# Moving half of the per-layer-embedding projection ahead of the second feed-forward, sharing residual adds with GpSimd, and trimming start-up work

A Trainium2 kernel in raw Bass, reviewed for correctness before it was run.

## The reference

~~~python
import jax, jax.numpy as jnp
from jax import lax
import numpy as np
import math
D_MODEL = 1024
BATCH = 1
SEQ = 256
DEPTH = 1
CHUNK = 64
N_META = 16
Q_BLOCK = 128
HEAD_DIM = 64
N_HEADS_FOX = 8
N_HEADS_SB = 8
WIDTH_FOX = N_HEADS_FOX * HEAD_DIM
WIDTH_SB = N_HEADS_SB * HEAD_DIM
D_FF = 2816
CONV_WIDTH = 3
EPS = 1e-6
SPLIT_SIZES = (WIDTH_FOX, WIDTH_FOX, WIDTH_FOX, N_HEADS_FOX,
               WIDTH_SB, WIDTH_SB, WIDTH_SB, D_MODEL, D_MODEL)
PROJ_WIDTH = sum(SPLIT_SIZES)
SPLIT_POINTS = tuple(sum(SPLIT_SIZES[:i + 1]) for i in range(len(SPLIT_SIZES) - 1))
def rms_norm(x, g):
    xf = x.astype(jnp.float32)
    y = xf * lax.rsqrt(jnp.mean(xf * xf, axis=-1, keepdims=True) + EPS)
    return (y * g.astype(jnp.float32)).astype(x.dtype)
def _split_heads(t, n_heads):
    b, l, _ = t.shape
    return t.reshape(b, l, n_heads, HEAD_DIM).transpose(0, 2, 1, 3)
def _merge_heads(t):
    b, h, l, d = t.shape
    return t.transpose(0, 2, 1, 3).reshape(b, l, h * d)
def forgetting_attention(q, k, v, log_f):
    seq_len = q.shape[2]
    scale = HEAD_DIM ** -0.5
    c = jnp.cumsum(log_f, axis=-1)
    outs = []
    for start in range(0, seq_len, Q_BLOCK):
        end = min(start + Q_BLOCK, seq_len)
        s = jnp.einsum('bhqd,bhkd->bhqk', q[:, :, start:end], k[:, :, :end],
                       preferred_element_type=jnp.float32) * scale
        s = s + c[:, :, start:end, None] - c[:, :, None, :end]
        t_pos = jnp.arange(start, end)[:, None]
        s_pos = jnp.arange(end)[None, :]
        s = jnp.where(s_pos <= t_pos, s, -jnp.inf)
        p = jax.nn.softmax(s, axis=-1)
        outs.append(jnp.einsum('bhqk,bhkd->bhqd', p.astype(v.dtype), v[:, :, :end]))
    return jnp.concatenate(outs, axis=2)
def stick_breaking_attention(q, k, v):
    seq_len = q.shape[2]
    scale = HEAD_DIM ** -0.5
    outs = []
    for start in range(0, seq_len, Q_BLOCK):
        end = min(start + Q_BLOCK, seq_len)
        z = jnp.einsum('bhqd,bhkd->bhqk', q[:, :, start:end], k[:, :, :end],
                       preferred_element_type=jnp.float32) * scale
        t_pos = jnp.arange(start, end)[:, None]
        s_pos = jnp.arange(end)[None, :]
        causal = s_pos < t_pos
        log_keep = jnp.where(causal, jax.nn.log_sigmoid(-z), 0.0)
        later = lax.cumsum(log_keep, axis=3, reverse=True) - log_keep
        a = jnp.where(causal, jnp.exp(jax.nn.log_sigmoid(z) + later), 0.0)
        outs.append(jnp.einsum('bhqk,bhkd->bhqd', a.astype(v.dtype), v[:, :, :end]))
    return jnp.concatenate(outs, axis=2)
def causal_depthwise_conv(u, w, b):
    seq_len = u.shape[1]
    up = jnp.pad(u, ((0, 0), (CONV_WIDTH - 1, 0), (0, 0)))
    out = b.astype(u.dtype)
    for i in range(CONV_WIDTH):
        out = out + w[i] * up[:, i:i + seq_len]
    return out
def first_inputs(seed: int = 0) -> dict:
    key = jax.random.key(seed)
    ks = jax.random.split(key, 13)
    x = jax.random.normal(ks[0], (BATCH, SEQ, D_MODEL), jnp.float32)
    meta_tokens = jax.random.normal(ks[1], (N_META, D_MODEL), jnp.float32)
    norm_gains = 1.0 + 0.05 * jax.random.normal(ks[2], (DEPTH, 4, D_MODEL), jnp.float32)
    w_in = jax.random.normal(ks[3], (DEPTH, D_MODEL, PROJ_WIDTH), jnp.float32) * D_MODEL ** -0.5
    b_forget = jax.random.uniform(ks[4], (DEPTH, N_HEADS_FOX), jnp.float32, minval=1.0, maxval=6.0)
    w_o_fox = jax.random.normal(ks[5], (DEPTH, WIDTH_FOX, D_MODEL), jnp.float32) * WIDTH_FOX ** -0.5
    w_o_sb = jax.random.normal(ks[6], (DEPTH, WIDTH_SB, D_MODEL), jnp.float32) * WIDTH_SB ** -0.5
    w_out = jax.random.normal(ks[7], (DEPTH, D_MODEL, D_MODEL), jnp.float32) * D_MODEL ** -0.5
    w_up = jax.random.normal(ks[8], (DEPTH, D_MODEL, 2 * D_FF), jnp.float32) * D_MODEL ** -0.5
    conv_w = jax.random.normal(ks[9], (DEPTH, CONV_WIDTH, 2 * D_FF), jnp.float32) * CONV_WIDTH ** -0.5
    conv_b = 0.02 * jax.random.normal(ks[10], (DEPTH, 2 * D_FF), jnp.float32)
    w_down = jax.random.normal(ks[11], (DEPTH, D_FF, D_MODEL), jnp.float32) * D_FF ** -0.5
    return {"x": x, "meta_tokens": meta_tokens, "norm_gains": norm_gains, "w_in": w_in,
            "b_forget": b_forget, "w_o_fox": w_o_fox, "w_o_sb": w_o_sb, "w_out": w_out,
            "w_up": w_up, "conv_w": conv_w, "conv_b": conv_b, "w_down": w_down}
def first_block(x, meta_tokens, norm_gains, w_in, b_forget, w_o_fox, w_o_sb, w_out,
              w_up, conv_w, conv_b, w_down):
    batch = x.shape[0]
    meta = jnp.broadcast_to(meta_tokens[None].astype(x.dtype), (batch, N_META, D_MODEL))
    h = jnp.concatenate([meta, x], axis=1)
    for layer in range(DEPTH):
        xn = rms_norm(h, norm_gains[layer, 0])
        proj = xn @ w_in[layer]
        q_a, k_a, v_a, f_a, q_b, k_b, v_b, g_a, g_b = jnp.split(proj, SPLIT_POINTS, axis=-1)
        log_f = jax.nn.log_sigmoid((f_a + b_forget[layer]).astype(jnp.float32))
        o_a = forgetting_attention(_split_heads(q_a, N_HEADS_FOX), _split_heads(k_a, N_HEADS_FOX),
                                   _split_heads(v_a, N_HEADS_FOX), log_f.transpose(0, 2, 1))
        o_b = stick_breaking_attention(_split_heads(q_b, N_HEADS_SB), _split_heads(k_b, N_HEADS_SB),
                                       _split_heads(v_b, N_HEADS_SB))
        y_a = _merge_heads(o_a) @ w_o_fox[layer]
        y_b = _merge_heads(o_b) @ w_o_sb[layer]
        mixed = (jax.nn.sigmoid(g_a) * y_a + jax.nn.sigmoid(g_b) * y_b) @ w_out[layer]
        h = h + rms_norm(mixed, norm_gains[layer, 1])
        xn = rms_norm(h, norm_gains[layer, 2])
        u = causal_depthwise_conv(xn @ w_up[layer], conv_w[layer], conv_b[layer])
        u_gate, u_val = jnp.split(u, 2, axis=-1)
        ffn = (jax.nn.gelu(u_gate, approximate=True) * u_val) @ w_down[layer]
        h = h + rms_norm(ffn, norm_gains[layer, 3])
    return h[:, N_META:]
PLE_DIM = 256
N_DIFF_HEADS = 8
DIFF_HEAD_DIM = 64
DIFF_V_DIM = 2 * DIFF_HEAD_DIM
N_RET_HEADS = 4
RET_KEY_DIM = 128
RET_VAL_DIM = 2 * RET_KEY_DIM
D_FF_2 = 4 * D_MODEL
RET_CHUNK = 128
DIFF_QK_W = N_DIFF_HEADS * 2 * DIFF_HEAD_DIM
DIFF_V_W = N_DIFF_HEADS * DIFF_V_DIM
RET_QK_W = N_RET_HEADS * RET_KEY_DIM
RET_V_W = N_RET_HEADS * RET_VAL_DIM
IN_SPLITS = (DIFF_QK_W, DIFF_QK_W, DIFF_V_W,
             RET_QK_W, RET_QK_W, RET_V_W, RET_V_W,
             D_MODEL, D_MODEL)
D_IN = sum(IN_SPLITS)
def rms_norm_2(x, g):
    xf = x.astype(jnp.float32)
    y = xf * lax.rsqrt(jnp.mean(xf * xf, axis=-1, keepdims=True) + EPS)
    return (y * g.astype(jnp.float32)).astype(x.dtype)
def alibi_slopes(n_heads):
    return 2.0 ** (-8.0 * jnp.arange(1, n_heads + 1, dtype=jnp.float32) / n_heads)
def diff_attention(q, k, v, lam):
    B, S, H, _, d = q.shape
    e = v.shape[-1]
    n_blocks = S // Q_BLOCK
    scale = d ** -0.5
    kpos = jnp.arange(S)
    slopes = alibi_slopes(H)[:, None, None, None]
    def block(i):
        start = i * Q_BLOCK
        qb = lax.dynamic_slice_in_dim(q, start, Q_BLOCK, axis=1)
        s = jnp.einsum('bqhcd,bkhcd->bhcqk', qb, k).astype(jnp.float32) * scale
        qpos = start + jnp.arange(Q_BLOCK)
        dist = (qpos[:, None] - kpos[None, :]).astype(jnp.float32)
        logits = jnp.where(dist >= 0, s - slopes * dist, -jnp.inf)
        probs = jax.nn.softmax(logits, axis=-1)
        a = probs[:, :, 0] - lam * probs[:, :, 1]
        return jnp.einsum('bhqk,bkhe->bqhe', a.astype(v.dtype), v)
    out = lax.map(block, jnp.arange(n_blocks))
    return out.transpose(1, 0, 2, 3, 4).reshape(B, S, H, e)
def retention(q, k, v):
    B, S, H, dk = q.shape
    dv = v.shape[-1]
    C = RET_CHUNK
    n_chunks = S // C
    dt = q.dtype
    log_gamma = jnp.log(1.0 - 2.0 ** (-5.0 - jnp.arange(H, dtype=jnp.float32)))
    pos = jnp.arange(C, dtype=jnp.float32)
    rel = pos[:, None] - pos[None, :]
    decay_intra = jnp.where(rel >= 0, jnp.exp(log_gamma[:, None, None] * rel), 0.0).astype(dt)
    q_decay = jnp.exp(log_gamma[None, :] * (pos[:, None] + 1.0)).astype(dt)
    k_decay = jnp.exp(log_gamma[:, None] * (C - 1.0 - pos[None, :])).astype(dt)
    chunk_decay = jnp.exp(log_gamma * C).astype(dt)
    k = k * (dk ** -0.5)
    to_chunks = lambda t: t.reshape(B, n_chunks, C, H, t.shape[-1]).transpose(1, 0, 2, 3, 4)
    qc, kc, vc = to_chunks(q), to_chunks(k), to_chunks(v)
    def step(R, inp):
        qi, ki, vi = inp
        s = jnp.einsum('bnhk,bmhk->bhnm', qi, ki) * decay_intra
        intra = jnp.einsum('bhnm,bmhv->bnhv', s, vi)
        cross = jnp.einsum('bnhk,bhkv->bnhv', qi, R) * q_decay[None, :, :, None]
        R_new = R * chunk_decay[None, :, None, None] + jnp.einsum('bmhk,bmhv,hm->bhkv', ki, vi, k_decay)
        return R_new, intra + cross
    R0 = jnp.zeros((B, H, dk, dv), dt)
    _, out = lax.scan(step, R0, (qc, kc, vc))
    return out.transpose(1, 0, 2, 3, 4).reshape(B, S, H, dv)
def second_inputs(seed: int = 0) -> dict:
    key = jax.random.key(seed)
    ks = jax.random.split(key, 24)
    f32 = jnp.float32
    nrm = lambda k, shape, s: (jax.random.normal(k, shape, f32) * s)
    gain = lambda k, shape: 1.0 + 0.02 * jax.random.normal(k, shape, f32)
    L = DEPTH
    return {
        "x": nrm(ks[0], (BATCH, SEQ, D_MODEL), 1.0),
        "p": nrm(ks[1], (DEPTH, BATCH, SEQ, PLE_DIM), 1.0),
        "g_mix": gain(ks[2], (L, D_MODEL)),
        "w_in": nrm(ks[3], (L, D_MODEL, D_IN), D_MODEL ** -0.5),
        "lam_q1": nrm(ks[4], (L, DIFF_HEAD_DIM), 0.1),
        "lam_k1": nrm(ks[5], (L, DIFF_HEAD_DIM), 0.1),
        "lam_q2": nrm(ks[6], (L, DIFF_HEAD_DIM), 0.1),
        "lam_k2": nrm(ks[7], (L, DIFF_HEAD_DIM), 0.1),
        "g_diff_sub": gain(ks[8], (L, DIFF_V_DIM)),
        "g_ret_sub": gain(ks[9], (L, N_RET_HEADS, RET_VAL_DIM)),
        "w_branch_diff": nrm(ks[10], (L, DIFF_V_W, D_MODEL), DIFF_V_W ** -0.5),
        "w_branch_ret": nrm(ks[11], (L, RET_V_W, D_MODEL), RET_V_W ** -0.5),
        "w_out": nrm(ks[12], (L, D_MODEL, D_MODEL), D_MODEL ** -0.5),
        "g_mlp": gain(ks[13], (L, D_MODEL)),
        "w_ff1": nrm(ks[14], (L, D_MODEL, D_FF_2), D_MODEL ** -0.5),
        "w_ff2": nrm(ks[15], (L, D_FF_2, D_MODEL), D_FF_2 ** -0.5),
        "g_ple": gain(ks[16], (L, D_MODEL)),
        "w_ple_gate": nrm(ks[17], (L, D_MODEL, D_MODEL), D_MODEL ** -0.5),
        "w_ple": nrm(ks[18], (L, PLE_DIM, D_MODEL), PLE_DIM ** -0.5),
        "g_final": gain(ks[19], (D_MODEL,)),
    }
def second_block(x, p, g_mix, w_in, lam_q1, lam_k1, lam_q2, lam_k2, g_diff_sub, g_ret_sub,
              w_branch_diff, w_branch_ret, w_out, g_mlp, w_ff1, w_ff2, g_ple, w_ple_gate,
              w_ple, g_final):
    B, S, _ = x.shape
    split_idx = list(np.cumsum(IN_SPLITS)[:-1])
    for i in range(DEPTH):
        h = rms_norm_2(x, g_mix[i])
        proj = h @ w_in[i]
        qa, ka, va, qr, kr, vr, gr, gate_a, gate_r = jnp.split(proj, split_idx, axis=-1)
        lam_init = 0.8 - 0.6 * math.exp(-0.3 * i)
        lam = (jnp.exp(jnp.sum(lam_q1[i] * lam_k1[i]).astype(jnp.float32))
               - jnp.exp(jnp.sum(lam_q2[i] * lam_k2[i]).astype(jnp.float32)) + lam_init)
        qa = qa.reshape(B, S, N_DIFF_HEADS, 2, DIFF_HEAD_DIM)
        ka = ka.reshape(B, S, N_DIFF_HEADS, 2, DIFF_HEAD_DIM)
        va = va.reshape(B, S, N_DIFF_HEADS, DIFF_V_DIM)
        ya = diff_attention(qa, ka, va, lam)
        ya = (rms_norm_2(ya, g_diff_sub[i]) * (1.0 - lam_init)).reshape(B, S, DIFF_V_W)
        qr = qr.reshape(B, S, N_RET_HEADS, RET_KEY_DIM)
        kr = kr.reshape(B, S, N_RET_HEADS, RET_KEY_DIM)
        vr = vr.reshape(B, S, N_RET_HEADS, RET_VAL_DIM)
        yr = rms_norm_2(retention(qr, kr, vr), g_ret_sub[i]).reshape(B, S, RET_V_W)
        yr = jax.nn.silu(gr) * yr
        mixed = (jax.nn.sigmoid(gate_a) * (ya @ w_branch_diff[i])
                 + jax.nn.sigmoid(gate_r) * (yr @ w_branch_ret[i]))
        x = x + mixed @ w_out[i]
        h2 = rms_norm_2(x, g_mlp[i])
        x = x + jnp.square(jax.nn.relu(h2 @ w_ff1[i])) @ w_ff2[i]
        gate_p = jax.nn.sigmoid(rms_norm_2(x, g_ple[i]) @ w_ple_gate[i])
        x = x + gate_p * (p[i] @ w_ple[i])
    return rms_norm_2(x, g_final)
def setup_inputs(seed=0):
    out = dict(first_inputs(seed))
    for name, value in second_inputs(seed + 1).items():
        if name != "x":
            out[name + "_2"] = value
    return out
def reference(
    x, meta_tokens, norm_gains, w_in, b_forget, w_o_fox, w_o_sb, w_out, w_up, conv_w, conv_b,
    w_down, p_2, g_mix_2, w_in_2, lam_q1_2, lam_k1_2, lam_q2_2, lam_k2_2, g_diff_sub_2,
    g_ret_sub_2, w_branch_diff_2, w_branch_ret_2, w_out_2, g_mlp_2, w_ff1_2, w_ff2_2, g_ple_2,
    w_ple_gate_2, w_ple_2, g_final_2,
):
    x = first_block(
        x, meta_tokens, norm_gains, w_in, b_forget, w_o_fox, w_o_sb, w_out, w_up, conv_w,
        conv_b, w_down,
    )
    return second_block(
        x, p_2, g_mix_2, w_in_2, lam_q1_2, lam_k1_2, lam_q2_2, lam_k2_2, g_diff_sub_2,
        g_ret_sub_2, w_branch_diff_2, w_branch_ret_2, w_out_2, g_mlp_2, w_ff1_2, w_ff2_2,
        g_ple_2, w_ple_gate_2, w_ple_2, g_final_2,
    )
_drawn_inputs = setup_inputs
def setup_inputs(seed=0):
    import zlib
    import numpy as np
    out = dict(_drawn_inputs(seed))
    spreads = {}
    factors = {'conv_b': 3.039,
     'g_mix_2': 5.298,
     'lam_q1_2': 200.0,
     'lam_k1_2': 5.993,
     'lam_q2_2': 40.84,
     'lam_k2_2': 23.877,
     'g_diff_sub_2': 190.3,
     'g_ret_sub_2': 37.996,
     'g_mlp_2': 13.837,
     'g_ple_2': 200.0,
     'w_ple_gate_2': 31.568,
     'p_2': 8.0,
     'w_ple_2': 8.0}
    for name, (base, spread) in spreads.items():
        noise = np.random.default_rng([zlib.crc32(name.encode()), seed]).standard_normal(out[name].shape)
        drawn = base * np.exp(spread * noise) if base else spread * noise
        out[name] = __import__('jax').numpy.asarray(drawn.astype(out[name].dtype))
    for name, factor in factors.items():
        out[name] = (out[name] * factor).astype(out[name].dtype)
    return out
~~~

## The kernel before

This version passed the check below.

Parts that the change does not touch are left out, as marked.

~~~python
from contextlib import ExitStack
import numpy as np
import concourse.bass as bass
from concourse import mybir
P = 128
F32 = mybir.dt.float32
F32R = mybir.dt.float32r
ALU = mybir.AluOpType
ACT = mybir.ActivationFunctionType
AX = mybir.AxisListType
EXP_SET = "natural_log_exp_and_others"
SIG_SET = "sigmoid_and_others"
GELU_SET = "gelu_apprx_tanh_and_others"
NM = 16
L = 272
T0 = 14
LQ = L - T0
S = 256
KT = 8
FF1 = 22
FF2 = 32
EPS = 1e-6
NEG = -3.0e38
BIG = 2.0 ** 108
LAG1, LAG2 = 1, 2
WARM = 10
N_BLOCKS = (8 + 4) + (8 + 4) + 1 + 16 + 8 + 8 + 3 * FF1 + (16 + 8) + (8 + 8) + 8 + 16 + 16 + 8 + 2 * FF2 + 2 + 8
class Queue:
    def __init__(self, engine, sem):
        self.e, self.sem, self.n, self.seen = engine, sem, 0, {}
    def wait(self, *tokens):
        for sem, value in tokens:
            if self.seen.get(sem.name, 0) < value:
                self.seen[sem.name] = value
                self.e.wait_ge(sem, value)
    def do(self, fn, *tokens, signal=True):
        self.wait(*tokens)
        if not signal:
            fn(self.e)
            return None
        self.n += 1
        fn(self.e).then_inc(self.sem, 1)
        return (self.sem, self.n)
    def raw(self, fn):
        fn(self.e)
class Slots:
    def __init__(self, bufs):
        self.bufs, self.at, self.readers = list(bufs), 0, {}
    def take(self):
        i = self.at % len(self.bufs)
        self.at += 1
        return self.bufs[i], self.readers.get(i, ()), i
    def give(self, i, *tokens):
        self.readers[i] = tokens
def program(nc, wts, xT, cst, fcst, lamv, pT, out):
    ctx = ExitStack()
    with ctx:
        def sb(name, shape, dt=F32):
            return ctx.enter_context(nc.sbuf_tensor(name, shape, dt))
        def sem(name):
            return ctx.enter_context(nc.semaphore(name))
        NRAW, NHL = 4, 4
        raw = sb("raw", [P, NRAW, 1024])
        wh = sb("wh", [P, NHL, 1024], F32R)
        wl = sb("wl", [P, NHL, 1024], F32R)
        hT = sb("hT", [P, KT, L])
        xnh = sb("xnh", [P, KT, L], F32R)
        xnl = sb("xnl", [P, KT, L], F32R)
        a1h = sb("a1h", [P, KT, LQ], F32R)
        a1l = sb("a1l", [P, KT, LQ], F32R)
        a2h = sb("a2h", [P, KT, S], F32R)
        a2l = sb("a2l", [P, KT, S], F32R)
        qk = sb("qk", [P, 16, L])
        va = sb("va", [P, 12, 512])
        gt = sb("gt", [P, 16, LQ])
        gr = sb("gr", [P, KT, S])
        work = sb("work", [P, 8, 416])
        tmpb = sb("tmpb", [P, 6, L])
# ... lines 79 to 88 left out
        bank = [ctx.enter_context(nc.psum_tensor(f"bank{i}", [P, 512], F32)) for i in range(8)]
        s_raw = [sem(f"s_raw{i}") for i in range(NRAW)]
        s_in = [sem(f"s_in{i}") for i in range(6)]
        s_out = sem("s_out")
        pe, act, dve = Queue(nc.tensor, sem("s_pe")), Queue(nc.scalar, sem("s_act")), Queue(nc.vector, sem("s_dve"))
        pool, sp = Queue(nc.gpsimd, sem("s_pool")), Queue(nc.sync, sem("s_sp"))
        ident = csb[:, C_IDENT:C_IDENT + 128]
        ones = onesb[:, :]
        negu = csb[:, C_NEGU:C_NEGU + 128]
        negone = csb[:, C_NEG1:C_NEG1 + 128]
# ... lines 99 to 101 left out
        mmask = csb[:, C_MMASK:C_MMASK + 128]
        def load_in(i, dst, src):
            sp.raw(lambda e: e.dma_start(dst, src).then_inc(s_in[i], 16))
            return (s_in[i], 16)
        stream = {"loaded": 0, "split": 0, "token": {}, "read": {}, "freed": {}}
        def load_block(i):
            s = i % NRAW
            if i >= NRAW:
                sp.wait(*stream["read"][i - NRAW])
            sp.raw(lambda e: e.dma_start(raw[:, s, :], wts[i]).then_inc(s_raw[s], 16))
            stream["loaded"] = i + 1
        def split_block(i):
            while stream["loaded"] <= i:
                load_block(stream["loaded"])
# ... lines 116 to 136 left out
        cursor = {"block": 0}
        def next_block():
            i = cursor["block"]
            cursor["block"] += 1
            return (*block(i), i)
        def mm(o, lhsT, rhs, start, stop, *tokens, signal=False):
            return pe.do(lambda e: e.matmul(o, lhsT, rhs, start=start, stop=stop, skip_group_check=True),
                         *tokens, signal=signal)
        background, held = [], set()
        IN_FLIGHT = 4
# ... lines 147 to 162 left out
        def use_all_banks(tokens_by_bank):
# ... lines 164 to 166 left out
            return order
        def project(xh, xl, ks, o, wh_, wl_, xtok, wtok, kx=None, start=True, stop=True, extra=()):
            for n, k in enumerate(ks):
                x = kx[n] if kx else n
# ... lines 171 to 177 left out
            return t
        def split_act(src, hi, lo, tok, free=()):
            th = act.do(lambda e: e.activation(hi, src, ACT.Copy), tok, *free)
            tl = dve.do(lambda e: e.tensor_tensor(lo, src, hi.bitcast(F32), ALU.subtract), tok, th, *free)
# ... lines 182 to 184 left out
        t_x = [load_in(0, hT[:, 0:4, :], xT[0:4].rearrange("k p t -> p k t")),
               load_in(5, hT[:, 4:8, :], xT[4:8].rearrange("k p t -> p k t"))]
        t_x = [t_x[k // 4] for k in range(KT)]
        t_col = load_in(2, ccol[:, :], fcst)
        for i in range(NRAW):
            load_block(i)
        t_cst = load_in(1, csb[:, :], cst)
        t_lam = load_in(3, lamb[:, :, :], lamv)
        eps = ccol[:, COL_EPS:COL_EPS + 1]
        sq = Slots(range(2))
        tmp = Slots(range(6))
        rbuf = Slots(range(2))
        def square_sum(src, tok, b, n, first, last, btok=()):
            _, free, i = sq.take()
            t = act.do(lambda e: e.activation(sqb[:, i, 0:n], src, ACT.Square), *tok, *free)
            tm = mm(b, ones, sqb[:, i, 0:n], first, last, t, t_ones, *btok, signal=True)
            sq.give(i, tm)
            return tm
        def rsqrt(b, n, width, tok, set_name=None):
            _, free, i = rbuf.take()
            if set_name:
                act.raw(lambda e: e.preload_act_table_set(EXP_SET))
# ... lines 207 to 210 left out
        def normalise(src, r, tr, gcol, n, hi, lo, toks, free=()):
            done, before = [], None
            for k in range(KT + 1):
                now = None
                if k < KT:
                    _, tfree, i = tmp.take()
                    t = dve.do(lambda e, k=k, i=i: e.scalar_tensor_tensor(
                        tmpb[:, i, 0:n], src(k), ccol[:, gcol + k:gcol + k + 1], r, ALU.mult, ALU.mult),
                        tr, t_col, toks[k], *tfree)
                    th = act.do(lambda e, k=k, i=i: e.activation(hi(k), tmpb[:, i, 0:n], ACT.Copy), t, *free)
                    now = (k, i, t, th)
                if before:
# ... lines 223 to 225 left out
                    tmp.give(i, tl)
                    done.append(tl)
                before = now
            return done
        def norm_all(src, gcol, n, hi, lo, toks, free, load_set=True, b=None, summed=None):
            if summed is None:
                b_, bfree, bi = main.take()
                b = bank[b_][:, 0:n]
                for k in range(KT):
                    tm = square_sum(src(k), [toks[k]], b, n, k == 0, k == KT - 1, bfree if k == 0 else ())
                r, tl1, tr, ri = rsqrt(b, n, 1024, tm, load_set)
                main.give(bi, tl1)
            else:
                r, tl1, tr, ri = rsqrt(b, n, 1024, summed, load_set)
            done = normalise(src, r, tr, gcol, n, hi, lo, toks, free)
            rbuf.give(ri, (dve.sem, dve.n))
            return done, tl1
        XH = lambda n0, n1: (lambda k: xnh[:, k, n0:n1])
        XL = lambda n0, n1: (lambda k: xnl[:, k, n0:n1])
        hk = lambda k: hT[:, k, :]
        for i in range(WARM):
            mm(bank[1][:, 0:128], ones, ones, True, True, t_ones)
        b_, _, bi_ = main.take()
        for k in range(KT):
            x2 = qk[:, k, :]
            if k % 2:
                t = dve.do(lambda e, k=k, x2=x2: e.tensor_tensor(x2, hk(k), hk(k), ALU.mult), t_x[k])
            else:
                t = act.do(lambda e, k=k, x2=x2: e.activation(x2, hk(k), ACT.Square), t_x[k])
            tm = mm(bank[b_][:, 0:L], ones, x2, k == 0, k == KT - 1, t, signal=True)
        split_block(0)
        split_block(1)
        xn_tok, tl1 = norm_all(hk, COL_G0, L, XH(0, L), XL(0, L), t_x, (), load_set=None, b=bank[b_][:, 0:L], summed=tm)
        main.give(bi_, tl1)
        ready = []
        def group(g, n0, n1, ring):
            i0 = cursor["block"]
            wt = block(i0)[2]
            cursor["block"] += g
            got = [ring.take() for _ in range(g)]
            xh, xl = XH(n0, n1), XL(n0, n1)
            for k in range(KT):
                for j in range(g):
                    s_ = (i0 + j) % NHL
                    h, l = wh[:, s_, k * 128:(k + 1) * 128], wl[:, s_, k * 128:(k + 1) * 128]
                    o = bank[got[j][0]][:, 0:n1 - n0]
                    mm(o, h, xh(k), k == 0, False, stream["token"][i0 + j], xn_tok[k], *(got[j][1] if k == 0 else ()))
                    mm(o, h, xl(k), False, False)
                    t = mm(o, l, xh(k), False, k == KT - 1, signal=k == KT - 1)
                    if k == KT - 1:
                        stream["freed"][i0 + j] = t
                        ready.append((o, t, got[j][2]))
        def tile(n0, n1, ring, skip=None):
            if ready:
                return ready.pop(0)
            h, l, wt, i = next_block()
            b, bfree, bi = ring.take()
            if bi == skip:
                b, bfree, bi = ring.take()
            o = bank[b][:, 0:n1 - n0]
            t = project(XH(n0, n1), XL(n0, n1), range(KT), o, h, l, xn_tok, wt, extra=bfree)
            stream["freed"][i] = t
            return o, t, bi
        def out_tile(n0, n1, evac):
            o, t, bi = tile(n0, n1, main)
            toks = evac(o, t)
            main.give(bi, *toks)
            pump()
            return toks[-1]
        def copy_to(dst, scale=None, eng="act"):
            def evac(o, t):
                if eng == "act":
                    if scale is None:
                        return [act.do(lambda e: e.activation(dst, o, ACT.Copy), t)]
                    return [act.do(lambda e: e.activation(dst, o, ACT.Copy, scale=scale), t)]
                if scale is None:
                    return [dve.do(lambda e: e.tensor_copy(dst, o), t)]
                return [dve.do(lambda e: e.tensor_scalar(dst, o, scale, None, ALU.mult), t)]
            return evac
        def values(chunks, pieces, dst):
            got = [main.take() for _ in chunks]
            for q in range(4):
                h, l, wt, i = next_block()
                for kk in range(2):
                    k = 2 * q + kk
                    mh, ml = h[:, kk * 512:kk * 512 + 512], l[:, kk * 512:kk * 512 + 512]
                    for c, (c0, rows) in enumerate(chunks):
                        o = bank[got[c][0]][:, 0:512]
                        sh, sl = xnh[:, k, c0:c0 + 128], xnl[:, k, c0:c0 + 128]
                        mm(o, sh, mh, k == 0, False, wt, xn_tok[k], *(got[c][1] if k == 0 else ()))
                        mm(o, sh, ml, False, False)
                        t = mm(o, sl, mh, False, k == KT - 1, signal=True)
                    pump()
                stream["freed"][i] = t
            toks = []
            for c, (c0, rows) in enumerate(chunks):
                t1 = dve.do(lambda e, c=c, rows=rows: e.tensor_copy(dst(c)[0:rows, :], bank[got[c][0]][0:rows, 0:512]), t)
                main.give(got[c][2], t1)
                toks.append(t1)
            return toks
        CH1 = [(0, NM), (NM, 128), (NM + 128, 128)]
# ... lines 327 to 329 left out
        B_S, B_T, B_O = (3, 4), (5, 6), 7
# ... lines 331 to 529 left out
        g_tok = [out_tile(T0, L, copy_to(gt[:, m, :], None, "act" if m % 2 else "dve")) for m in range(16)]
        xn_read = (pe.sem, pe.n)
        drain_background()
        act.raw(lambda e: e.preload_act_table_set(SIG_SET))
# ... lines 534 to 539 left out
        gate_tok = gates(LQ)
        main = use_all_banks({0: main.readers.get(0, ()), 1: main.readers.get(1, ()), 2: main.readers.get(2, ()),
                              3: free_s[0], 4: free_s[1], 5: free_t[0], 6: free_t[1], 7: free_o["t"]})
        def mix(m, n, oa, ob, ta, tb):
            _, f1, i1 = tmp.take()
            _, f2, i2 = tmp.take()
            x1, x2 = tmpb[:, i1, 0:n], tmpb[:, i2, 0:n]
            t1 = dve.do(lambda e: e.tensor_tensor(x1, oa, gt[:, m, 0:n], ALU.mult), ta, gate_tok[m], *f1)
            t2 = dve.do(lambda e: e.tensor_tensor(x2, ob, gt[:, 8 + m, 0:n], ALU.mult), tb, *f2)
            t3 = pool.do(lambda e: e.tensor_tensor(x1, x1, x2, ALU.add), t1, t2)
            def split():
                th, tl = split_act(x1, xnh[:, m, 0:n], xnl[:, m, 0:n], t3, (xn_read,))
                tmp.give(i1, tl)
                tmp.give(i2, t3)
                mix_tok.append(tl)
            late.append(split)
            return t1, t2
        late = []
# ... lines 558 to 560 left out
        mix_tok = []
        A1H, A1L = (lambda k: a1h[:, k, :]), (lambda k: a1l[:, k, :])
        for m in range(8):
            h, l, wt, i = next_block()
            ba, fa, ia = main.take()
            bb, fb, ib = main.take()
            oa, ob = bank[ba][:, 0:LQ], bank[bb][:, 0:LQ]
            tb = project(A1H, A1L, range(4, 8), ob, h, l, o_tok, wt, kx=[4, 5, 6, 7], extra=fb)
            ta = project(A1H, A1L, range(0, 4), oa, h, l, o_tok, wt, kx=[0, 1, 2, 3], extra=fa)
            stream["freed"][i] = ta
            do_late()
            t1, t2 = mix(m, LQ, oa, ob, ta, tb)
            main.give(ia, t1)
            main.give(ib, t2)
        do_late()
        xn_tok = mix_tok
        act.raw(lambda e: e.preload_act_table_set(EXP_SET))
        bs, fs, is_ = main.take()
        ssb = bank[bs]
        mt_tok = []
        group(3, 0, LQ, main)
        for m in range(8):
            o, t, bi = tile(0, LQ, main, is_)
            tc = dve.do(lambda e, o=o, m=m: e.tensor_copy(qk[:, m, 0:LQ], o), t)
            if m:
                tm = square_sum(qk[:, m - 1, 0:LQ], [mt_tok[m - 1]], ssb[:, 0:LQ], LQ, m == 1, False, fs)
            mt_tok.append(tc)
            main.give(bi, tc)
        xn_read = t
        tm = square_sum(qk[:, 7, 0:LQ], [mt_tok[7]], ssb[:, 0:LQ], LQ, False, True)
        r, tl1, tr, ri = rsqrt(ssb[:, 0:LQ], LQ, 1024, tm)
        main.give(is_, tl1)
        def add_normed(src, r, tr, gcol, toks, n0, n1):
            b_, bfree, bi = main.take()
            b = bank[b_][:, 0:n1 - n0]
            done = []
            for k in range(KT):
                _, tfree, i = tmp.take()
                x = tmpb[:, i, 0:n1 - n0]
                t = dve.do(lambda e, k=k, x=x: e.scalar_tensor_tensor(
                    x, src(k), ccol[:, gcol + k:gcol + k + 1], r, ALU.mult, ALU.mult), tr, toks[k], *tfree)
                t = dve.do(lambda e, k=k, x=x: e.tensor_tensor(
                    hT[:, k, n0:n1], hT[:, k, n0:n1], x, ALU.add), t)
                tmp.give(i, t)
                done.append(t)
                tm = square_sum(hT[:, k, n0:n1], [t], b, n1 - n0, k == 0, k == KT - 1, bfree if k == 0 else ())
            return done, b, tm, bi
        h_tok, b, tm, bi = add_normed(lambda k: qk[:, k, 0:LQ], r, tr, COL_G1, mt_tok, T0, L)
        rbuf.give(ri, h_tok[-1])
        xn_tok, tl1 = norm_all(lambda k: hT[:, k, T0:L], COL_G2, LQ, XH(0, LQ), XL(0, LQ), h_tok, (xn_read,),
                               load_set=None, b=b, summed=tm)
        main.give(bi, tl1)
        act.raw(lambda e: e.preload_act_table_set(GELU_SET))
        readers = {i: main.readers.get(i, ()) for i in range(8)}
        def ffn(n_tiles, lag, up, get_z):
            for step in range(n_tiles + lag):
                if step < n_tiles:
                    up(step)
                j = step - lag + 1
                if j <= 0:
                    continue
                zh, zl, tz, give = get_z(j - 1)
                h, l, wt, i = next_block()
                for m in range(8):
                    o = bank[4 + m // 2][:, (m % 2) * S:(m % 2) * S + S]
                    extra = readers[4 + m // 2] if j == 1 and m % 2 == 0 else ()
                    a, c = h[:, m * 128:(m + 1) * 128], l[:, m * 128:(m + 1) * 128]
                    mm(o, a, zh, j == 1 and m % 2 == 0, False, wt, tz, *extra)
                    mm(o, a, zl, False, False)
                    t = mm(o, c, zh, False, j == n_tiles, signal=(m == 7 or j == n_tiles))
                    if j == n_tiles:
                        down_tok.append(t)
                stream["freed"][i] = t
                give(t)
        upb = Slots(range(4))
        for i in range(4):
            upb.give(i, *readers[i])
        zs = Slots(range(4))
        zinfo = {}
        def up_tile(n0, n1):
            return tile(n0, n1, upb)
        def conv_up(j):
            pieces = []
            for half in range(2):
                o, t, bi = up_tile(0, LQ)
                c = COL_CONV + 4 * (half * FF1 + j)
                _, f, i = tmp.take()
                x = tmpb[:, i, 0:S]
                t1 = act.do(lambda e, o=o, x=x, c=c: e.activation(x, o[:, 2:2 + S], ACT.Identity,
                                                                  bias=ccol[:, c + 3:c + 4], scale=ccol[:, c + 2:c + 3]), t, *f)
                for s in (1, 0):
                    t1 = dve.do(lambda e, o=o, x=x, c=c, s=s: e.scalar_tensor_tensor(
                        x, o[:, s:s + S], ccol[:, c + s:c + s + 1], x, ALU.mult, ALU.add), t1)
                upb.give(bi, t1)
                pieces.append((x, t1, i))
            (g, tg, ig), (v, tv, iv) = pieces
            t2 = act.do(lambda e: e.activation(g, g, ACT.Gelu_apprx_tanh), tg)
            t3 = dve.do(lambda e: e.tensor_tensor(v, g, v, ALU.mult), t2, tv)
            _, zf, zi = zs.take()
            zh, zl = a2h[:, zi, :], a2l[:, zi, :]
            th, tl = split_act(v, zh, zl, t3, zf)
            tmp.give(ig, t3)
            tmp.give(iv, tl)
            zinfo[j] = (zh, zl, tl, lambda t, zi=zi: zs.give(zi, t))
        down_tok = []
        group(3, 0, LQ, upb)
        ffn(FF1, LAG1, conv_up, lambda j: zinfo[j])
        xn_read = (pe.sem, pe.n)
        act.raw(lambda e: e.preload_act_table_set(EXP_SET))
        FD = lambda m: bank[4 + m // 2][:, (m % 2) * S:(m % 2) * S + S]
        main = Slots(range(4))
        for i in range(4):
            main.give(i, *upb.readers.get(i, ()))
# ... lines 674 to 707 left out
        CK = ((0, 128), (128, 384))
# ... lines 709 to 802 left out
        def ret_head(h):
# ... lines 804 to 818 left out
            for j in range(2):
                v = lambda c, j=j: va[:, 4 + 2 * (h // 2) + c, (h % 2) * 256 + j * 128:(h % 2) * 256 + (j + 1) * 128]
                mm(o[:, j * S:j * S + S], v(0), p[:, 0:256], j == 0, False, t1, *vr_tok, *free_o[par])
                t2 = mm(o[:, j * S + 128:j * S + S], v(1), p[:, 256:384], False, j == 1, signal=True)
            wfree[4 * par] = (t2,)
            yr = qk[:, 2 * h:2 * h + 2, 0:S]
            t3 = dve.do(lambda e: e.tensor_copy(yr, o[:, 0:512].rearrange("p (j n) -> p j n", j=2)), t2, ya_tok[2 * h + 1])
            free_o[par] = (t3,)
            held.difference_update([("w", par), ("o", par)])
            ts = [act.do(lambda e, j=j: e.activation(qk[:, 8 + 2 * h + j, 0:S], qk[:, 2 * h + j, 0:S], ACT.Square), t3)
                  for j in range(2)]
            yield from pause(2)
            yield from hold("t")
            ssb = bank[B_T2][:, 0:S]
            for j in range(2):
                tm = mm(ssb, ones, qk[:, 8 + 2 * h + j, 0:S], j == 0, j == 1, ts[j], *free_t[0], signal=True)
            r, t4, tr, ri = rsqrt(ssb, S, 256, tm)
            free_t[0] = (t4,)
            for j in range(2):
                g = COL_GRET + 2 * h + j
                t5 = dve.do(lambda e, j=j, g=g: e.scalar_tensor_tensor(
                    qk[:, 2 * h + j, 0:S], qk[:, 2 * h + j, 0:S], ccol[:, g:g + 1], r, ALU.mult, ALU.mult), tr)
                yr_tok[2 * h + j] = t5
            rbuf.give(ri, t5)
            held.remove("t")
        def silu(m):
            _, f, i = tmp.take()
            x = tmpb[:, i, 0:S]
            t1 = act.do(lambda e: e.activation(x, gr[:, m, :], ACT.Sigmoid), gr_tok[m], *f)
            t2 = dve.do(lambda e: e.tensor_tensor(gr[:, m, :], gr[:, m, :], qk[:, m, 0:S], ALU.mult), t1, yr_tok[m])
            t3 = dve.do(lambda e: e.tensor_tensor(x, x, gr[:, m, :], ALU.mult), t1, t2)
            yield
            th, tl = split_act(x, a2h[:, m, :], a2l[:, m, :], t3)
            tmp.give(i, tl)
            yr_tok[m] = tl
        background += [ret_head(h) for h in range(4)]
        gr_tok = [out_tile(0, S, copy_to(gr[:, m, :], None, "act" if m % 2 else "dve")) for m in range(8)]
        drain_background()
        act.raw(lambda e: e.preload_act_table_set(SIG_SET))
        background += [silu(m) for m in range(8)]
        def sigmoid_to(dst):
            return lambda o, t: [act.do(lambda e: e.activation(dst, o, ACT.Sigmoid), t)]
        g_tok = [out_tile(0, S, sigmoid_to(gt[:, m, 0:S])) for m in range(16)]
        gate_tok = {m: g_tok[8 + m] for m in range(8)}
        xn_read = (pe.sem, pe.n)
        drain_background()
        main = use_all_banks({0: main.readers.get(0, ()), 1: main.readers.get(1, ()), 2: main.readers.get(2, ()),
                              3: free_s[0], 4: free_s[1], 5: free_t[0], 6: free_o[0], 7: free_o[1]})
        mix_tok = []
        A1 = (lambda k: a1h[:, k, 0:S]), (lambda k: a1l[:, k, 0:S])
        A2 = (lambda k: a2h[:, k, :]), (lambda k: a2l[:, k, :])
        for m in range(8):
            res = []
            for (ah, al), tk in ((A1, ya_tok), (A2, yr_tok)):
                h, l, wt, i = next_block()
                b, bfree, bi = main.take()
                o = bank[b][:, 0:S]
                t = project(ah, al, range(KT), o, h, l, tk, wt, extra=bfree)
                stream["freed"][i] = t
                res.append((o, t, bi))
            (oa, ta, ia), (ob, tb, ib) = res
            do_late()
            t1, t2 = mix(m, S, oa, ob, ta, tb)
            main.give(ia, t1)
            main.give(ib, t2)
        do_late()
        xn_tok = mix_tok
        act.raw(lambda e: e.preload_act_table_set(EXP_SET))
        bs, fs, is_ = main.take()
        ssb = bank[bs][:, 0:S]
        new_tok = []
        group(3, 0, S, main)
        for m in range(8):
            o, t, bi = tile(0, S, main, is_)
            tc = dve.do(lambda e, o=o, m=m: e.tensor_tensor(xk(m), xk(m), o, ALU.add), t)
            if m:
                square_sum(xk(m - 1), [new_tok[m - 1]], ssb, S, m == 1, False, fs)
            new_tok.append(tc)
            main.give(bi, tc)
        xn_read = t
        tm = square_sum(xk(7), [new_tok[7]], ssb, S, False, True)
        xn_tok, tl1 = norm_all(xk, COL_GMLP, S, XH(0, S), XL(0, S), new_tok, (xn_read,), load_set=None, b=ssb, summed=tm)
        main.give(is_, tl1)
        readers = {i: main.readers.get(i, ()) for i in range(8)}
        upb = Slots(range(4))
        for i in range(4):
            upb.give(i, *readers[i])
        zs = Slots(range(4))
        for i in range(4):
            zs.give(i, (pe.sem, pe.n))
        def relu_up(j):
            o, t, bi = up_tile(0, S)
            _, f, i = tmp.take()
            x = tmpb[:, i, 0:S]
            t1 = act.do(lambda e: e.activation(x, o, ACT.Relu), t, *f)
            upb.give(bi, t1)
            t2 = dve.do(lambda e: e.tensor_tensor(x, x, x, ALU.mult), t1)
            _, zf, zi = zs.take()
            zh, zl = a2h[:, zi, :], a2l[:, zi, :]
            th, tl = split_act(x, zh, zl, t2, zf)
            tmp.give(i, tl)
            zinfo[j] = (zh, zl, tl, lambda t, zi=zi: zs.give(zi, t))
        down_tok = []
        group(3, 0, S, upb)
        ffn(FF2, LAG2, relu_up, lambda j: zinfo[j])
        xn_read = (pe.sem, pe.n)
        pp = lambda k: qk[:, 8 + k, 0:S]
        p_f = lambda k: qk[:, k, 0:S]
        t_p = (s_in[4], 16)
        sp.wait(yr_tok[7])
        load_in(4, qk[:, 0:2, 0:S], pT.rearrange("k p t -> p k t"))
        pt = []
        for k in range(2):
            pt.append(split_act(p_f(k), a1h[:, k, 0:S], a1l[:, k, 0:S], t_p, (xn_read,))[1])
        ple_up = Slots(range(4))
        for i in range(4):
            ple_up.give(i, *upb.readers.get(i, ()))
        pp_tok = []
        new_tok = []
        for m in range(8):
            new_tok.append(dve.do(lambda e, m=m: e.tensor_tensor(xk(m), xk(m), FD(m), ALU.add), down_tok[7]))
        bsum = bank[4][:, 0:S]
        for m in range(8):
            if m % 4 == 0:
                h, l, wt, i = next_block()
            b, bfree, bi = ple_up.take()
            o = bank[b][:, 0:S]
            t = project(A1[0], A1[1], [2 * (m % 4), 2 * (m % 4) + 1], o, h, l, pt, wt, kx=[0, 1], extra=bfree)
            if m % 4 == 3:
                stream["freed"][i] = t
            tc = act.do(lambda e, o=o, m=m: e.activation(pp(m), o, ACT.Copy), t)
            ple_up.give(bi, tc)
            pp_tok.append(tc)
            tm = square_sum(xk(m), [new_tok[m]], bsum, S, m == 0, m == KT - 1, (new_tok[7],) if m == 0 else ())
        xn_tok, tl1 = norm_all(xk, COL_GPLE, S, XH(0, S), XL(0, S), new_tok, (xn_read,), load_set=None, b=bsum, summed=tm)
        act.raw(lambda e: e.preload_act_table_set(SIG_SET))
        main = Slots([0, 1, 2, 3, 5, 6, 7])
        for i in range(4):
            main.give(i, *ple_up.readers.get(i, ()))
        for i in (4, 5, 6):
            main.give(i, new_tok[7])
        bsum = bank[4][:, 0:S]
        fin_tok = []
        group(3, 0, S, main)
        for m in range(8):
            o, t, bi = tile(0, S, main)
            _, f, ti = tmp.take()
            x = tmpb[:, ti, 0:S]
            t1 = act.do(lambda e, o=o, x=x: e.activation(x, o, ACT.Sigmoid), t, *f)
            main.give(bi, t1)
            t2 = dve.do(lambda e, x=x, m=m: e.tensor_tensor(x, x, pp(m), ALU.mult), t1, pp_tok[m])
            t3 = dve.do(lambda e, x=x, m=m: e.tensor_tensor(xk(m), xk(m), x, ALU.add), t2)
            tmp.give(ti, t3)
            if m:
                square_sum(xk(m - 1), [fin_tok[m - 1]], bsum, S, m == 1, False, (tl1,))
            fin_tok.append(t3)
        tm = square_sum(xk(7), [fin_tok[7]], bsum, S, False, True)
        r, t4, tr, ri = rsqrt(bsum, S, 1024, tm, True)
        for k in range(KT):
            g = COL_GFIN + k
            t = dve.do(lambda e, k=k, g=g: e.scalar_tensor_tensor(
                xk(k), xk(k), ccol[:, g:g + 1], r, ALU.mult, ALU.mult), tr)
            if k % 2 == 1:
                sp.wait(t)
                sp.raw(lambda e, k=k: e.dma_start(out[k - 1:k + 1].rearrange("k p t -> p k t"),
                                                  hT[:, k - 1:k + 1, NM:L]).then_inc(s_out, 16))
        sp.wait((s_out, 64))
        assert cursor["block"] == N_BLOCKS and stream["loaded"] == N_BLOCKS, (cursor, stream["loaded"], N_BLOCKS)
C_IDENT, C_NEGU, C_NEG1 = 0, 128, 256
C_FMASK = 384
C_DIST = C_FMASK + 416
C_DECAY = C_DIST + 384
C_MMASK = C_DECAY + 4 * 384
C_SEL = C_MMASK + 128
NCST = C_SEL + 8
COL_G0, COL_G1, COL_G2, COL_G3, COL_GMIX, COL_GMLP, COL_GPLE, COL_GFIN = (8 * i for i in range(8))
COL_BF, COL_GDIFF, COL_GRET, COL_EPS = 64, 65, 66, 74
COL_CONV = 75
NCOL = COL_CONV + 4 * 2 * FF1 + 1
def constants():
# ... lines 999 to 1014 left out
    c[0:2, C_MMASK:C_MMASK + 128] = np.tile(np.where(np.arange(NM)[None, :] <= T0 + np.arange(2)[:, None], 0.0, NEG), (1, 8))
    c[0:8, C_SEL:C_SEL + 8] = np.eye(8)
    return c
def kernel(**inputs):
    import concourse.bacc as _bacc
    from concourse.bass_utils import run_bass_kernel_spmd as _run
    a = {k: np.asarray(v) for k, v in inputs.items()}
    def stationary(w):
        k, m = w.shape
        return w.reshape(k // P, P, m // P, P).transpose(2, 1, 0, 3).reshape(m // P, P, k)
    def moving(w):
        return w.reshape(4, 2, P, 512).transpose(0, 2, 1, 3).reshape(4, P, 1024)
    def both(w0, w1):
        return np.stack([stationary(w0), stationary(w1)], 1).reshape(-1, P, 1024)
    w_in = a["w_in"][0]
    at = np.cumsum([0, 512, 512, 512, 8, 512, 512, 512, 1024, 1024])
    qa, ka, v_a, fa, qb, kb, v_b, ga, gb = (w_in[:, s:e] for s, e in zip(at[:-1], at[1:]))
    f_pad = np.concatenate([fa, np.zeros((1024, 120), np.float32)], 1)
    up = stationary(a["w_up"][0])
    down = a["w_down"][0].reshape(FF1, P, 1024)
    ff = []
    for j in range(FF1 + LAG1):
        if j < FF1:
            ff += [up[j], up[FF1 + j]]
        if j >= LAG1:
            ff.append(down[j - LAG1])
    w2 = a["w_in_2"][0]
    at = np.cumsum([0, 1024, 1024, 1024, 512, 512, 1024, 1024, 1024, 1024])
    q2, k2, v2, qr, kr, vr, g_r, g_a2, g_r2 = (w2[:, s:e] for s, e in zip(at[:-1], at[1:]))
    bd, br = stationary(a["w_branch_diff_2"][0]), stationary(a["w_branch_ret_2"][0])
    f1, f2 = stationary(a["w_ff1_2"][0]), a["w_ff2_2"][0].reshape(FF2, P, 1024)
    ff2 = []
    for j in range(FF2 + LAG2):
        if j < FF2:
            ff2.append(f1[j])
        if j >= LAG2:
            ff2.append(f2[j - LAG2])
    wp = a["w_ple_2"][0].reshape(2, P, 2, 4, P).transpose(2, 1, 3, 0, 4).reshape(2, P, 1024)
    wo = np.concatenate([a["w_o_fox"][0], a["w_o_sb"][0]], 0)
    wts = np.concatenate([
        moving(v_b), moving(v_a), stationary(f_pad), both(qb, kb), both(qa, ka),
        stationary(ga), stationary(gb), stationary(wo), stationary(a["w_out"][0]), np.stack(ff),
        moving(v2[:, 0:512]), moving(v2[:, 512:]), both(q2, k2), stationary(qr), stationary(kr),
        moving(vr[:, 0:512]), moving(vr[:, 512:]), stationary(g_r), stationary(g_a2), stationary(g_r2),
        np.stack([x for m in range(8) for x in (bd[m], br[m])]), stationary(a["w_out_2"][0]), np.stack(ff2),
        wp, stationary(a["w_ple_gate_2"][0])], 0)
    assert wts.shape[0] == N_BLOCKS, wts.shape
    tokens = np.concatenate([a["meta_tokens"], a["x"][0]], 0)
    xT = np.ascontiguousarray(tokens.T).reshape(KT, P, L)
    col = lambda g: g.reshape(-1, P).T
    b8 = np.zeros((P, 1), np.float32)
    b8[0:8, 0] = a["b_forget"][0]
    conv = np.concatenate([a["conv_w"][0], a["conv_b"]], 0).reshape(4, 2 * FF1, P).transpose(2, 1, 0).reshape(P, -1)
    ng = a["norm_gains"][0]
    fcst = np.concatenate([
        col(ng[0]), col(ng[1]), col(ng[2]), col(ng[3]), col(a["g_mix_2"][0]), col(a["g_mlp_2"][0]), col(a["g_ple_2"][0]),
        col(a["g_final_2"]), b8, col(a["g_diff_sub_2"][0]), col(a["g_ret_sub_2"][0]), np.full((P, 1), EPS, np.float32),
        conv, np.zeros((P, 1), np.float32)], 1)
    assert fcst.shape[1] == NCOL
    lam = np.stack([a[n][0] for n in ("lam_q1_2", "lam_k1_2", "lam_q2_2", "lam_k2_2")])
    arrays = {
        "wts": wts, "xT": xT, "cst": constants(), "fcst": np.ascontiguousarray(fcst),
        "lamv": np.ascontiguousarray(np.broadcast_to(lam[None], (P, 4, 64))),
        "pT": np.ascontiguousarray(a["p_2"][0, 0].T).reshape(2, P, S),
    }
    nc = _bacc.Bacc("TRN2", target_bir_lowering=False, num_devices=1)
    args = [nc.dram_tensor(f"in_{n}", v.shape, F32, kind="ExternalInput").ap() for n, v in arrays.items()]
    args.append(nc.dram_tensor("out_0", (KT, P, S), F32, kind="ExternalOutput").ap())
    program(nc, *args)
    r = _run(nc, [{f"in_{n}": v for n, v in arrays.items()}], core_ids=[0])
    got = r.results[0]["out_0"]
    return np.ascontiguousarray(got.reshape(1024, S).T)[None]
~~~

## The change

The change shortens the serial stretches around the norms. Half of the p projection (`ple(range(4), spare)`) now runs on TensorE while the norm before the second feed-forward is computed. The other half runs after that feed-forward, with the weight stream reordered to match. Even-numbered residual adds in `add_normed` move to GpSimd. The final adds wait only for their own PSUM bank, and their squares go to free `qk` rows. Two warm-up matmuls and one early weight split are dropped.

~~~diff
--- before.py
+++ after.py
@@ -22,9 +22,9 @@
 EPS = 1e-6
 NEG = -3.0e38
 BIG = 2.0 ** 108
 LAG1, LAG2 = 1, 2
-WARM = 10
+WARM = 8
 N_BLOCKS = (8 + 4) + (8 + 4) + 1 + 16 + 8 + 8 + 3 * FF1 + (16 + 8) + (8 + 8) + 8 + 16 + 16 + 8 + 2 * FF2 + 2 + 8
 class Queue:
     def __init__(self, engine, sem):
         self.e, self.sem, self.n, self.seen = engine, sem, 0, {}
@@ -253,9 +253,8 @@
             else:
                 t = act.do(lambda e, k=k, x2=x2: e.activation(x2, hk(k), ACT.Square), t_x[k])
             tm = mm(bank[b_][:, 0:L], ones, x2, k == 0, k == KT - 1, t, signal=True)
         split_block(0)
-        split_block(1)
         xn_tok, tl1 = norm_all(hk, COL_G0, L, XH(0, L), XL(0, L), t_x, (), load_set=None, b=bank[b_][:, 0:L], summed=tm)
         main.give(bi_, tl1)
         ready = []
         def group(g, n0, n1, ring):
@@ -598,9 +597,9 @@
                 _, tfree, i = tmp.take()
                 x = tmpb[:, i, 0:n1 - n0]
                 t = dve.do(lambda e, k=k, x=x: e.scalar_tensor_tensor(
                     x, src(k), ccol[:, gcol + k:gcol + k + 1], r, ALU.mult, ALU.mult), tr, toks[k], *tfree)
-                t = dve.do(lambda e, k=k, x=x: e.tensor_tensor(
+                t = (pool if k % 2 == 0 else dve).do(lambda e, k=k, x=x: e.tensor_tensor(
                     hT[:, k, n0:n1], hT[:, k, n0:n1], x, ALU.add), t)
                 tmp.give(i, t)
                 done.append(t)
                 tm = square_sum(hT[:, k, n0:n1], [t], b, n1 - n0, k == 0, k == KT - 1, bfree if k == 0 else ())
@@ -882,13 +881,31 @@
             main.give(ia, t1)
             main.give(ib, t2)
         do_late()
         xn_tok = mix_tok
+        mixed = (pe.sem, pe.n)
         act.raw(lambda e: e.preload_act_table_set(EXP_SET))
         bs, fs, is_ = main.take()
         ssb = bank[bs][:, 0:S]
+        pp = lambda k: qk[:, 8 + k, 0:S]
+        sp.wait(yr_tok[7])
+        t_p = load_in(4, qk[:, 0:2, 0:S], pT.rearrange("k p t -> p k t"))
+        pp_tok = []
+        def ple(tiles, ring):
+            for m in tiles:
+                if m % 4 == 0:
+                    h, l, wt, i = next_block()
+                b, bfree, bi = ring.take()
+                o = bank[b][:, 0:S]
+                t = project(A1[0], A1[1], [2 * (m % 4), 2 * (m % 4) + 1], o, h, l, pt, wt, kx=[0, 1], extra=bfree)
+                if m % 4 == 3:
+                    stream["freed"][i] = t
+                tc = act.do(lambda e, o=o, m=m: e.activation(pp(m), o, ACT.Copy), t)
+                ring.give(bi, tc)
+                pp_tok.append(tc)
         new_tok = []
         group(3, 0, S, main)
+        pt = [split_act(qk[:, k, 0:S], a1h[:, k, 0:S], a1l[:, k, 0:S], t_p, (mixed,))[1] for k in range(2)]
         for m in range(8):
             o, t, bi = tile(0, S, main, is_)
             tc = dve.do(lambda e, o=o, m=m: e.tensor_tensor(xk(m), xk(m), o, ALU.add), t)
             if m:
@@ -896,8 +913,14 @@
             new_tok.append(tc)
             main.give(bi, tc)
         xn_read = t
         tm = square_sum(xk(7), [new_tok[7]], ssb, S, False, True)
+        spare = Slots([i for i in range(8) if i != bs])
+        for i in range(7):
+            spare.give(i, *main.readers.get(spare.bufs[i], ()))
+        ple(range(4), spare)
+        for i in range(4):
+            main.give(spare.bufs[i], pp_tok[i])
         xn_tok, tl1 = norm_all(xk, COL_GMLP, S, XH(0, S), XL(0, S), new_tok, (xn_read,), load_set=None, b=ssb, summed=tm)
         main.give(is_, tl1)
         readers = {i: main.readers.get(i, ()) for i in range(8)}
         upb = Slots(range(4))
@@ -921,44 +944,25 @@
         down_tok = []
         group(3, 0, S, upb)
         ffn(FF2, LAG2, relu_up, lambda j: zinfo[j])
         xn_read = (pe.sem, pe.n)
-        pp = lambda k: qk[:, 8 + k, 0:S]
-        p_f = lambda k: qk[:, k, 0:S]
-        t_p = (s_in[4], 16)
-        sp.wait(yr_tok[7])
-        load_in(4, qk[:, 0:2, 0:S], pT.rearrange("k p t -> p k t"))
-        pt = []
-        for k in range(2):
-            pt.append(split_act(p_f(k), a1h[:, k, 0:S], a1l[:, k, 0:S], t_p, (xn_read,))[1])
         ple_up = Slots(range(4))
         for i in range(4):
             ple_up.give(i, *upb.readers.get(i, ()))
-        pp_tok = []
-        new_tok = []
-        for m in range(8):
-            new_tok.append(dve.do(lambda e, m=m: e.tensor_tensor(xk(m), xk(m), FD(m), ALU.add), down_tok[7]))
+        new_tok = [dve.do(lambda e, m=m: e.tensor_tensor(xk(m), xk(m), FD(m), ALU.add), down_tok[m - m % 2 + 1])
+                   for m in range(8)]
+        x2 = [act.do(lambda e, m=m: e.activation(qk[:, m, 0:S], xk(m), ACT.Square), new_tok[m], pt[1]) for m in range(8)]
+        ple(range(4, 8), ple_up)
         bsum = bank[4][:, 0:S]
         for m in range(8):
-            if m % 4 == 0:
-                h, l, wt, i = next_block()
-            b, bfree, bi = ple_up.take()
-            o = bank[b][:, 0:S]
-            t = project(A1[0], A1[1], [2 * (m % 4), 2 * (m % 4) + 1], o, h, l, pt, wt, kx=[0, 1], extra=bfree)
-            if m % 4 == 3:
-                stream["freed"][i] = t
-            tc = act.do(lambda e, o=o, m=m: e.activation(pp(m), o, ACT.Copy), t)
-            ple_up.give(bi, tc)
-            pp_tok.append(tc)
-            tm = square_sum(xk(m), [new_tok[m]], bsum, S, m == 0, m == KT - 1, (new_tok[7],) if m == 0 else ())
+            tm = mm(bsum, ones, qk[:, m, 0:S], m == 0, m == KT - 1, x2[m], new_tok[1], signal=m == KT - 1)
         xn_tok, tl1 = norm_all(xk, COL_GPLE, S, XH(0, S), XL(0, S), new_tok, (xn_read,), load_set=None, b=bsum, summed=tm)
         act.raw(lambda e: e.preload_act_table_set(SIG_SET))
         main = Slots([0, 1, 2, 3, 5, 6, 7])
         for i in range(4):
             main.give(i, *ple_up.readers.get(i, ()))
         for i in (4, 5, 6):
             main.give(i, new_tok[7])
-        bsum = bank[4][:, 0:S]
         fin_tok = []
         group(3, 0, S, main)
         for m in range(8):
             o, t, bi = tile(0, S, main)
@@ -1055,10 +1059,10 @@
         moving(v_b), moving(v_a), stationary(f_pad), both(qb, kb), both(qa, ka),
         stationary(ga), stationary(gb), stationary(wo), stationary(a["w_out"][0]), np.stack(ff),
         moving(v2[:, 0:512]), moving(v2[:, 512:]), both(q2, k2), stationary(qr), stationary(kr),
         moving(vr[:, 0:512]), moving(vr[:, 512:]), stationary(g_r), stationary(g_a2), stationary(g_r2),
-        np.stack([x for m in range(8) for x in (bd[m], br[m])]), stationary(a["w_out_2"][0]), np.stack(ff2),
-        wp, stationary(a["w_ple_gate_2"][0])], 0)
+        np.stack([x for m in range(8) for x in (bd[m], br[m])]), stationary(a["w_out_2"][0]), wp[0:1], np.stack(ff2),
+        wp[1:2], stationary(a["w_ple_gate_2"][0])], 0)
     assert wts.shape[0] == N_BLOCKS, wts.shape
     tokens = np.concatenate([a["meta_tokens"], a["x"][0]], 0)
     xT = np.ascontiguousarray(tokens.T).reshape(KT, P, L)
     col = lambda g: g.reshape(-1, P).T
~~~

## The check

The check is the build for the chip, then a run in the instruction-level simulator with its race detector on. The run must end, and the outputs must be finite and agree with the reference within bounds. The ways it can end:

A. it passes
B. a data race: two accesses to the same memory (SBUF, PSUM or DRAM) that nothing orders, a PSUM bank conflict among them
C. a semaphore race: a wait that different increments can meet, or an increment or clear that is not ordered with a wait and can change what the wait sees
D. deadlock or hang: instructions wait on each other for ever, whether the build finds the cycle, the simulator stops, or the run times out
E. NaN or inf turns up in an output or on the way
F. wrong values: finite, but they differ from the reference by more than the check allows
G. a read of memory that was never written or still holds another tile's data, or an access out of bounds
H. the build refuses the kernel: no space, an operand or instruction that the hardware rules do not allow, or a check of the builder such as low-precision accumulation
I. the chip stops the program with an error

## The review, before the run

**Weight stream order.** This is the first thing a move like this can break.
- The host now packs `w_out_2` (8 blocks), `wp[0:1]`, `ff2`, `wp[1:2]`, then the gate.
- The code consumes `group(3)` plus five tiles (8 blocks), `ple(range(4))` (1), the feed-forward (64), `ple(range(4, 8))` (1), then the gate (8). The orders match and N_BLOCKS is unchanged.
- `stream["freed"][i] = t` is set at m = 3 and m = 7, before the next block is requested.

**Dropped `split_block(1)`.** `block` is not shown. `group` reads `stream["token"][i0 + j]` for j up to 2 after a single `block(i0)` and then moves the cursor by g. So `block` must catch up on every unsplit block, and block 1 is split on demand.

**PSUM around the first `ple`.**
- The 16 takes in the mix loop return `main` to index 0, so `ssb` is bank 0.
- `group` takes banks 1–3 and the tiles take 4–7. The last tile skips bank 0 and takes bank 1.
- `spare` holds banks 1–7 with `main`'s readers, so `ple` writes banks 1–4 after the DVE adds that read them.
- `main.give(spare.bufs[i], pp_tok[i])` hands those ACT reads on. `upb` (banks 0–3) and the down accumulators (bank 4 onward) then wait for `tl1` and `pp_tok`.
- This relies on slot index equal to bank number, which the older `readers[4 + m // 2]` already assumed.

**PSUM after the feed-forward.**
- `down_tok[m - m % 2 + 1]` gives 1, 1, 3, 3, 5, 5, 7, 7. DVE therefore reads a bank only after both its halves are finished, while PE writes later banks.
- `bsum` reuses bank 4 behind `new_tok[1]`, the second and last read of that bank.
- The gate's sum in bank 4 waits `tl1`. Banks 5–7 wait `new_tok[7]`.

**`qk` reuse.**
- The p load into rows 0–1 waits `yr_tok[7]`, which on DVE follows every silu read of those rows. Earlier ACT squares reach it through PE and the norm.
- `x2` overwrites rows 0–7 after `new_tok[m]` and `pt[1]`, so both split reads of p are done.
- `pp` uses rows 8–15, which nothing in the feed-forward touches. `pp_tok` is still appended in order 0 to 7.

**`a1h`/`a1l` reuse.** The branch projection is the last reader. `mixed` is taken after its final signalled matmul, and both the ACT and DVE split writes wait for it. The feed-forward uses `a2h`/`a2l`, so p survives until the second `ple`.

**GpSimd adds.** This deserves the least trust, because the second call of `add_normed` is hidden.
- Pool waits the DVE product `t`, and `tmp.give(i, t)` carries the Pool token.
- ACT's square waits it, and `normalise` waits `toks[k]` on DVE. Later DVE updates of `hT` are thus ordered after Pool.
- `rbuf.give(ri, h_tok[-1])` is k = 7, still a DVE token, so every read of `r` is covered.
- Pool touches only SBUF; PSUM operands stay in the DVE product. This respects the Trainium skill's PSUM page, which gives GpSimd no access there.
- A hidden use of `h_tok[7]` as "all of hT is done" would miss k = 6. A use as "DVE has read the banks" stays right. The visible call uses per-k tokens.

**Semaphores and hangs.** `s_in[4]` still gets one increment of 16, because the old load is removed. Every token points to an instruction emitted earlier, so queue order admits no cycle. The SP wait on `yr_tok[7]` is also backward. `s_out` still reaches 64.

**Numerics and legality.** The sums keep their order. `ones` against fp32 `qk` is already used in the first norm. Square, Relu and Copy run under the same table set as before. No tile is added.

Chances: A 88%, B 5%, C 1%, D 1%, E 1%, F 2%, G 1%, H 1%, I 0%.

Forecast: A

## The result

The version passed the check.

## An earlier try

An earlier version of this change failed with a data race:

~~~text
PsumBankConflict: PSUM bank conflict (core 0): PE WRITE(bank4) and the earlier DVE READ(bank4) both use PSUM bank 4, partitions 0-31, and nothing orders them: the earlier instruction is DVE instruction #1055 and engine PE is only synchronized with DVE instructions through #1054. Two engines may not access one 2048-byte PSUM bank within the same 32-partition quadrant at the same time, reads included and whether or not their bytes overlap (here partitions 0-127 on DVE and 0-127 on PE): the bank is one single-ported RAM per partition and the hardware does not arbitrate. On trn2 the NEFF runs to completion and NRT reports TRAINIUM_NC_ERROR_TYPE_PSUM_COLLISION (NRT_EXEC_COMPLETED_WITH_ERR, code 1004), a colliding read can return corrupted data and a colliding Activation or DVE write is mostly dropped; measured for every pairing of a PE write, an Activation read or write and a DVE read or write in one block, clean across quadrants and across banks. Order the two with a semaphore wait, or put them on different banks. (neuron-cc's scheduler fences such pairs, in a pass concourse does not run; Tile serializes the accesses to each PSUM bank.)
[cut]
~~~

From that version to this one:

~~~diff
--- before.py
+++ after.py
@@ -948,19 +948,19 @@
         ple_up = Slots(range(4))
         for i in range(4):
             ple_up.give(i, *upb.readers.get(i, ()))
         new_tok = [dve.do(lambda e, m=m: e.tensor_tensor(xk(m), xk(m), FD(m), ALU.add), down_tok[m - m % 2 + 1])
                    for m in range(8)]
         x2 = [act.do(lambda e, m=m: e.activation(qk[:, m, 0:S], xk(m), ACT.Square), new_tok[m], pt[1]) for m in range(8)]
         ple(range(4, 8), ple_up)
         bsum = bank[4][:, 0:S]
         for m in range(8):
-            tm = mm(bsum, ones, qk[:, m, 0:S], m == 0, m == KT - 1, x2[m], signal=m == KT - 1)
+            tm = mm(bsum, ones, qk[:, m, 0:S], m == 0, m == KT - 1, x2[m], new_tok[1], signal=m == KT - 1)
         xn_tok, tl1 = norm_all(xk, COL_GPLE, S, XH(0, S), XL(0, S), new_tok, (xn_read,), load_set=None, b=bsum, summed=tm)
         act.raw(lambda e: e.preload_act_table_set(SIG_SET))
         main = Slots([0, 1, 2, 3, 5, 6, 7])
         for i in range(4):
             main.give(i, *ple_up.readers.get(i, ()))
         for i in (4, 5, 6):
             main.give(i, new_tok[7])
         fin_tok = []
         group(3, 0, S, main)
~~~

## Which parts matter

Each of these was run through the same check:

- the change without its part at lines 900 to 900 (from `xn_tok, tl1 = norm_all(xk, COL_GMLP, S, XH(0, S), XL(0, S), new_tok, (`) of the kernel before: was refused by the build ("IndexError: list index out of range /   line 1081, in kernel: program(nc, *args) /   line 967, in program: t2 = dve.do(lambda e, x=x, m=m: e.tensor_tensor(x, x, pp(m), ALU.mult), t1, pp_tok[m])")

## Why

**Bank 4 after the second feed-forward.** This is the place where the earlier try decides.

- `FD(0)` and `FD(1)` are the two halves of bank 4. `new_tok[0]` and `new_tok[1]` are the two consecutive DVE adds that read them.
- `bsum = bank[4][:, 0:S]` then makes TensorE write the same bank.
- The first matmul of that loop waits `x2[0]`. That Square waits `new_tok[0]` and `pt[1]`, so alone it orders TensorE only after the first add. The next DVE instruction, `new_tok[1]`, still reads bank 4.
- The tool message has this shape: the read is DVE #1055, and PE is synchronised through #1054.
- `ple(range(4, 8), ple_up)` sits between but does not help. Its four takes use four distinct slots and wait the old Relu readers. Its ACT copies come after the Squares, and no matmul there waits for them.
- The passing version differs only by `x2[m], new_tok[1]`. That one token closes the conflict.

The old code waited `new_tok[7]` at its first sum, which covered every add. The new code drops that wait so the sum can start sooner, and must then cover the last reader of the bank some other way, here by naming its token. Reading different columns is no defence: the Trainium skill's PSUM page says two engines may not be in one bank and quadrant together, even on disjoint bytes.

**The adds themselves.** `down_tok[m - m % 2 + 1]` makes each add wait for the second half of its bank. With `down_tok[m]`, DVE could read bank 4 for m = 0 while TensorE still wrote its other half. Not run.

**The early half of `ple`.** Leaving out the part at line 900 stops the build at `pp_tok[m]`. `ple(range(4, 8))` alone appends four tokens, so the index runs out at m = 4 of the gate loop. This shows that the two calls and the list belong together. It says nothing about the ordering inside that part.

- `spare` inherits `main`'s readers, so each new write waits for the residual add that read the bank.
- `main.give(spare.bufs[i], pp_tok[i])` records the ACT copies as readers for the feed-forward. Those copies also precede the `normalise` copies in the ACT queue, and `group` waits `xn_tok`, which follows them. The give-back may therefore not be the only guard. Not run.

**Weights.** The host places `wp[0:1]` after `w_out_2` and `wp[1:2]` after `ff2`, where the two calls take them. A mismatch would give wrong numbers while N_BLOCKS still agreed. Not run.

**SBUF reuse.** `(mixed,)` holds both split writes into `a1h` and `a1l` behind the last branch matmul. `sp.wait(yr_tok[7])` holds the p load behind the silu reads of `qk` rows 0–1. The new Squares wait `new_tok[m]`, a later token of the DVE semaphore than `pt[1]`, so DVE has read p before they overwrite it; by `Queue.wait`, `pt[1]` itself adds no wait. `pp` writes rows 8–15, which no visible code uses between the two calls.

**GpSimd adds.** The Pool add waits the DVE product, and its token goes to `tmp.give`, `done` and `square_sum`. The last entry of `done` (k = 7) is a DVE token, issued after all reads of `r`.

**Not settled.** The bodies of `block` and `use_all_banks` are not printed. Only the pass itself covers them, and with them the dropped `split_block(1)`.

## On a chip

The pass leaves open the speed, which was the aim: the Trainium skill's SBUF page says a VectorE instruction with two SBUF inputs and a GpSimd instruction that reads SBUF block each other, so the shared adds may gain less than expected. Whether the activation results on the chip equal the simulator's rests on nothing shown.

## The review in hindsight

The forecast of A was right. The deciding step was "`bsum` reuses bank 4 behind `new_tok[1]`, the second and last read of that bank", which is the one wait that separates this version from the earlier try. The step "DVE therefore reads a bank only after both its halves are finished" covered the other direction on the same bank.

The emphasis is thin at the deciding place. The review gave "the least trust" to the GpSimd adds and spent one line on the reuse of bank 4 by `bsum`. It did not show that the wait was necessary. Following `x2[0]` back would have shown it reaching only `new_tok[0]`, with another read of bank 4 next in the DVE queue. The `pp_tok` count was correct and agrees with the run that left out the first `ple` part.

## What to carry to other kernels

When one wide wait is replaced by a token per piece, list every access to each PSUM bank and check that the next engine to use the bank waits for the last access of each other engine, not only for the producer of its own operand. Two column halves of one bank count as the same place for this purpose. When one loop is split into two calls, check that the token list and the stream order still cover both.
